# A change to a kernel

A Trainium2 kernel in raw Bass. Each change is traced through the code before it is run; then its result is given, and at the end why.

## The inputs

From the reference program:

~~~python
D_MODEL = 1024
BATCH = 1
SEQ = 256
DEPTH = 1
SB_HEADS = 8
SB_HEAD_DIM = 64
MLA_HEADS = 8
QK_NOPE_DIM = 64
QK_ROPE_DIM = 32
V_HEAD_DIM = 64
Q_LORA_RANK = 256
KV_LORA_RANK = 128
SB_WIDTH = SB_HEADS * SB_HEAD_DIM
MLA_WIDTH = MLA_HEADS * V_HEAD_DIM
D_MIX = SB_WIDTH + MLA_WIDTH
IN_COLS = 3 * SB_WIDTH + Q_LORA_RANK + KV_LORA_RANK + QK_ROPE_DIM
D_FF = 2816
CONV_WIDTH = 3
PLE_DIM = 256
Q_BLOCK = 128
ROPE_THETA = 10000.0
NORM_EPS = 1e-6
MAX_POS_OFFSET = 4096
CHUNK = 64
D_MIX_2 = D_MODEL
C_CONV = D_MIX_2 // 4
CONV_WIDTH_2 = 31
N_HEADS = 8
HEAD_DIM = 64
D_ATT = N_HEADS * HEAD_DIM
D_Q_LAT = 256
D_KV_LAT = 128
IDX_HEADS = 8
IDX_DIM = 64
TOPK_MAX = 256
C_POOL = D_MIX_2 // 4
POOL_WINDOWS = (2, 4, 8, 16)
POOL_GROUP = C_POOL // 4
N_GROUPS = 4
EXPERTS_PER_GROUP = 8
N_EXPERTS = N_GROUPS * EXPERTS_PER_GROUP
D_EXPERT = 512
MOE_BLOCK = 128
EPS = 1e-6
IN_SPLITS = (C_CONV, C_CONV, D_Q_LAT, D_KV_LAT, IDX_HEADS * IDX_DIM, IDX_DIM, IDX_HEADS, C_POOL)
def setup_inputs(seed=0):
    out = dict(first_inputs(seed))
    for name, value in second_inputs(seed + 1).items():
        if name != "x":
            out[name + "_2"] = value
    return out
def setup_inputs(seed=0):
    import zlib
    import numpy as np
    out = dict(_drawn_inputs(seed))
    spreads = {}
    factors = {'conv_b': 6.183,
     'g_ple_gate': 5.526,
     'b_ple_gate': 8.0,
     'norm1_g_2': 8.0,
     'conv_b_2': 52.749,
     'conv_ln_g_2': 8.0,
     'conv_ln_b_2': 50.986,
     'q_norm_g_2': 8.0,
     'kv_norm_g_2': 8.0,
     'w_uq_2': 3.159,
     'w_uk_2': 3.061,
     'pool_scale_2': 5.623,
     'norm2_g_2': 5.33,
     'router_g_b_2': 8.0,
     'router_e_b_2': 8.0}
    for name, (base, spread) in spreads.items():
        noise = np.random.default_rng([zlib.crc32(name.encode()), seed]).standard_normal(out[name].shape)
        drawn = base * np.exp(spread * noise) if base else spread * noise
        out[name] = __import__('jax').numpy.asarray(drawn.astype(out[name].dtype))
    for name, factor in factors.items():
        out[name] = (out[name] * factor).astype(out[name].dtype)
    return out
~~~

## The kernel

This version passes the check below. Parts that the changes do not touch are left out, as marked.

~~~python
import math
import concourse.bass as bass
from concourse import mybir
from contextlib import ExitStack
import numpy as np
F32 = mybir.dt.float32
F32R = mybir.dt.float32r
I32 = mybir.dt.int32
ALU = mybir.AluOpType
ACT = mybir.ActivationFunctionType
AX = mybir.AxisListType
S = 256
NE = 32
RING = 6
SLOT = 4096
EPS = 1e-6
BIG = 1e30
GONE = -3.4e38
OUTSIDE = -3.0e38
COLS = [
    ("g_pre_mix", 8), ("g_q_lat", 2), ("g_kv_lat", 1), ("g_grp", 8), ("g_post_mix", 8), ("g_pre_ffn", 8),
    ("conv_w", 132), ("conv_b", 44), ("g_post_ffn", 8), ("g_ple_gate", 8), ("b_ple_gate", 8), ("g_post_ple", 8),
# ... lines 23 to 25 left out
COL = {}
NCOLS = 0
# ... lines 28 to 30 left out
CONSTS = [("ident", 128), ("ntri", 128), ("ones", 128), ("rcount", 512), ("freq", 1), ("sign", 1), ("rev", 16), ("iota", 32)]
CON = {}
NCON = 0
for _n, _c in CONSTS:
    CON[_n] = (NCON, _c)
    NCON += _c
STREAMS = ["win", "wqkv", "wo", "wup", "wdown", "wple", "wgate", "modw", "win2", "wsm2", "wout2", "exps"]
class Queue:
    def __init__(self, sem, serial=False):
        self.sem, self.count, self.items, self.serial = sem, 0, [], serial
    def __call__(self, fn, *waits, inc=1):
        if self.serial and self.count:
            waits += ((self.sem, self.count),)
        self.items.append((waits, fn, self.sem if inc else None, 1))
        self.count += 1 if inc else 0
        return (self.sem, self.count)
    def dma(self, fn, sem, value, *waits):
        self.items.append((waits, fn, sem, 16))
        return (sem, value)
    def emit(self, eng):
        seen = {}
        def wait(w):
            if w is None:
                return
            if isinstance(w, list):
                for x in w:
                    wait(x)
                return
            sem, v = w
            if v > seen.get(id(sem), 0):
                eng.wait_ge(sem, v)
                seen[id(sem)] = v
        for waits, fn, sem, by in self.items:
            for w in waits:
                wait(w)
            if fn is None:
                continue
            ins = fn(eng)
            if sem is not None:
                ins.then_inc(sem, by)
def build(nc, A, out, dbg=None):
    with ExitStack() as ctx:
        def sb(name, shape, dt=F32):
            return ctx.enter_context(nc.sbuf_tensor(name, shape, dt))
        def sem(name):
            return ctx.enter_context(nc.semaphore(name))
        ring = sb("ring", [128, RING * SLOT])
        xT = sb("xT", [128, 2048])
        hT = sb("hT", [128, 2048])
        sq = sb("sq", [128, 2048])
        yT = sb("yT", [128, 2048])
        with nc.sbuf_tensor("fr", [128, 17408], F32R) as fr:
            pass
        ar = sb("ar", [128, 17408])
        cols = sb("cols", [128, NCOLS])
        con = sb("con", [128, NCON])
        flag = sb("flag", [128, 1], I32)
        rb = sb("rb", [128, 2, S])
        sd = sb("sd", [128, 2, S])
        misc = sb("misc", [128, 384])
        ps = ctx.enter_context(nc.psum_tensor("ps", [128, 8, 512], F32))
        pe, act, dve = (Queue(sem(f"s_{n}")) for n in ("pe", "act", "dve"))
        pool = Queue(sem("s_pool"), serial=True)
        sp = Queue(None)
        s_ring = [sem(f"s_ring{i}") for i in range(RING)]
        s_out = sem("s_out")
        def load(name, dst, src):
            return sp.dma(lambda e: e.dma_start(dst, src), sem(f"s_{name}"), 16)
        def col(name, k=0, n=1):
            o = COL[name][0] + k
            return cols[:, o:o + n]
        def cn(name):
            o, n = CON[name]
            return con[:, o:o + n]
        def tile(buf, k, o=0):
            return buf[:, o + k * S:o + (k + 1) * S]
        def bank(b, lo=0, hi=512):
            return ps[:, b, lo:hi]
        uses = [0] * RING
        freed = [None] * RING
        turn = [0]
        class Slot:
            def __init__(self, src, n):
                i = turn[0] % RING
                turn[0] += 1
                self.i = i
                uses[i] += 1
                dst = ring[:, i * SLOT:i * SLOT + n]
                self.ready = sp.dma(lambda e: e.dma_start(dst, src), s_ring[i], 16 * uses[i], freed[i])
            def ap(self, lo, n):
                return ring[:, self.i * SLOT + lo:self.i * SLOT + lo + n]
            def free(self, token):
                freed[self.i] = token
        def stream(name, j, n=SLOT):
            return Slot(A[name][j][:, 0:n], n)
        read = [None] * 8
        nextb = [0]
        def take():
            b = nextb[0] % 8
            nextb[0] += 1
            return b
        def mm(o, l, r, start, stop, *waits, inc=0):
            return pe(lambda e: e.matmul(o, l, r, start=start, stop=stop, skip_group_check=True), *waits, inc=inc)
        def chain(o, pairs, *waits, first=True):
            n = len(pairs)
            for k, p in enumerate(pairs):
                t = mm(o, p[0], p[1], first and k == 0, k == n - 1, list(waits) if k == 0 else None,
                       p[2] if len(p) > 2 else None, inc=int(k == n - 1))
            return t
        def a_copy(o, i, *w, scale=1.0):
            return act(lambda e: e.activation(o, i, ACT.Copy, scale=scale), *w)
        def a_fn(o, i, f, *w, **kw):
            return act(lambda e: e.activation(o, i, f, **kw), *w)
        def v_copy(o, i, *w):
            return dve(lambda e: e.tensor_copy(o, i), *w)
        def v_tt(o, a, b, op, *w):
            return dve(lambda e: e.tensor_tensor(o, a, b, op), *w)
        def v_ts(o, a, s1, s2, op0, op1, *w):
            if op1 is None:
                return dve(lambda e: e.tensor_scalar(o, a, s1, None, op0), *w)
            return dve(lambda e: e.tensor_scalar(o, a, s1, s2, op0, op1), *w)
        def v_stt(o, a, s, b, op0, op1, *w):
            return dve(lambda e: e.scalar_tensor_tensor(out=o, in0=a, scalar=s, in1=b, op0=op0, op1=op1), *w)
        def p_tt(o, a, b, op, *w):
            return pool(lambda e: e.tensor_tensor(o, a, b, op), *w)
        def dump(name, ap, *waits):
            if dbg is not None:
                tk = sp.dma(lambda e: e.dma_start(dbg[name], ap), sem("sd_" + name), 16, *waits)
                for q in (pe, act, dve, pool):
                    q.items.append(((tk,), None, None, 0))
        d_x = load("x", xT[:, :], A["xT"])
        d_cols = load("cols", cols[:, :], A["cols"])
        d_con = load("con", con[:, :], A["con"])
        pos_i = sq[:, 1024:1024 + S].bitcast(I32)
# ... lines 165 to 168 left out
        t_half = dve(lambda e: e.memset(misc[:, 1:2], 0.0))
        def norm_scale(src, nt, dim, which, *waits):
            t = a_fn(sq[:, 0:nt * S], src, ACT.Square, *waits)
            b = take()
            t = chain(bank(b, 0, S), [(ones, tile(sq, k)) for k in range(nt)], t, read[b], d_con)
            r = rb[:, which, :]
            t = a_fn(sd[:, which, :], bank(b, 0, S), ACT.Sqrt, t, t_eps, bias=eps, scale=1.0 / dim)
            read[b] = t
            return r, dve(lambda e: e.reciprocal(r, sd[:, which, :]), t)
        def apply_norm(dst, src, gain, nt, r, t_r, *waits, at=0):
            out_t = []
            for k in range(nt):
                out_t.append(v_stt(tile(dst, k, at), tile(src, k), gain(k), r, ALU.mult, ALU.mult, t_r, d_cols, *waits))
            return out_t
        class Norm:
            def __init__(self, which, b):
                self.which, self.b, self.n, self.t = which, b, 0, None
                a_fn(misc[:, 2:3], eps, ACT.Sqrt, t_eps)
            def square(self, i, src, *waits):
                return a_fn(sq[:, i * 512:(i + 1) * 512], src, ACT.Square, self.t if i == 0 else None, *waits)
            def add(self, i, tok):
                for n in range(2):
                    k = 2 * i + n
                    self.t = mm(bank(self.b, 0, S), ones, tile(sq, k), k == 0, k == 7, tok, read[self.b] if k == 0 else None,
                                d_con, inc=int(n == 1))
            def end(self):
                r, d = rb[:, self.which, :], sd[:, self.which, :]
                read[self.b] = t = a_fn(d, bank(self.b, 0, S), ACT.Sqrt, self.t, t_eps, bias=eps, scale=1.0 / 1024)
                return r, dve(lambda e: e.reciprocal(r, d), t)
        def residual(src_banks, gain, r, t_r, nb):
            nx = Norm(1, nb)
            out = []
            for i, b in enumerate(src_banks):
                for n in range(2):
                    t = v_stt(tile(yT, 2 * i + n), bank(b, n * S, n * S + S), gain(2 * i + n), r, ALU.mult, ALU.mult, t_r, d_cols)
                read[b] = t
                o, y = xT[:, i * 512:(i + 1) * 512], yT[:, i * 512:(i + 1) * 512]
                t = p_tt(o, o, y, ALU.add, t)
                out.append(t)
                nx.add(i, nx.square(i, o, t))
            return out, nx.end()
# ... lines 210 to 212 left out
        qn, kvn, cosT, sinT, rt = 13824, 14336, 14592, 14848, 15104
        oT = hT
        t_qz = pool(lambda e: e.memset(ar[:, qz:qz + 2048], 0.0))
        R = slice(64, 96)
        pf, kk, an = ar[R, rt:rt + S], ar[R, rt + S:rt + 2 * S], ar[R, rt + 2 * S:rt + 3 * S]
        t = v_copy(pf, pos_i[R, :], d_pos)
        t = v_ts(pf, pf, con[R, CON["freq"][0]:CON["freq"][0] + 1], None, ALU.mult, None, t, d_con)
        t_ang = t
        C1, C2 = 6.28125, float(np.float32(round((2 * math.pi - 6.28125) * 2 ** 21) / 2 ** 21))
        C3 = 2 * math.pi - C1 - C2
        MAGIC = 12582912.0
        t_tab = []
        for name, add, dst in (("sin", 0.0, sinT), ("cos", 0.25, cosT)):
            t = v_ts(kk, pf, 1.0 / (2 * math.pi), add, ALU.mult, ALU.add, t, t_ang)
            t = v_ts(kk, kk, MAGIC, MAGIC, ALU.add, ALU.subtract, t)
            t = v_stt(an, kk, -C1, pf, ALU.mult, ALU.add, t)
            t = v_stt(an, kk, -C2, an, ALU.mult, ALU.add, t)
            t = v_stt(an, kk, -C3, an, ALU.mult, ALU.add, t)
            t = v_ts(an, an, add * 2 * math.pi, 3.1415925, ALU.add, ALU.min, t)
            t = v_ts(an, an, -3.1415925, None, ALU.max, None, t)
            t = a_fn(ar[R, dst:dst + S], an, ACT.Sin, t)
            if name == "sin":
                t = v_ts(ar[R, dst:dst + S], ar[R, dst:dst + S], con[R, CON["sign"][0]:CON["sign"][0] + 1], None,
                         ALU.mult, None, t)
            t_tab.append(t)
        r, t_r = norm_scale(xT[:, :], 8, 1024, 0, d_x)
        th = apply_norm(hT, xT, lambda k: col("g_pre_mix", k), 8, r, t_r)
        def tiles_of(w, m, nt=8, ncol=512, width=128, src=None, toks=None, at=0):
            src, toks = (hT, th) if src is None else (src, toks)
            return [(w.ap(k * ncol + m, width), tile(src, k, at), toks[k]) for k in range(nt)]
        w = stream("win", 0)
        t_q = []
        for j in range(2):
            b = take()
            chain(bank(b, 0, S), tiles_of(w, 256 * j), w.ready, read[b])
            t = chain(bank(b, S, 512), tiles_of(w, 256 * j + 128))
            for lo, hi, par in ((0, 64, 0), (64, 128, 1)):
                dst = ar[lo:hi, qz:qz + 2048].rearrange("p (m e t) -> p m e t", e=2, t=S)[:, 2 * j:2 * j + 2, par, :]
                src = ps[lo:hi, b, :].rearrange("p (m t) -> p m t", t=S)
                t2 = a_copy(dst, src, t, t_qz, scale=0.125)
            read[b] = t2
            t_q.append(t2)
        w.free(t)
        w = stream("win", 1)
# ... lines 257 to 275 left out
        chain(bank(bq, 0, S), tiles_of(w, 0, ncol=448), w.ready, read[bq])
        t1 = chain(bank(bq, S, 512), tiles_of(w, 128, ncol=448))
        chain(bank(bk, 0, S), tiles_of(w, 256, ncol=448), read[bk])
        bkr = take()
        chain(ps[R, bkr, 0:S], tiles_of(w, 384, ncol=448, width=32), read[bkr])
        t2 = chain(ps[R, bkr, S:512], tiles_of(w, 416, ncol=448, width=32))
        w.free(t2)
        lat = yT
        read[bq] = t1 = v_copy(lat[:, 0:512], bank(bq), t1)
        read[bk] = tk = v_copy(lat[:, 512:768], bank(bk, 0, S), t2)
# ... lines 286 to 289 left out
        read[bkr] = tb
        t_kr = v_tt(kr, kr, kr2, ALU.add, ta, tb)
        t_kmr = pool(lambda e: e.tensor_copy(
            ar[R, km:km + 2048].rearrange("p (h t) -> p h t", t=S),
            ar[R, rt:rt + S].rearrange("p (o t) -> p o t", o=1).broadcast_to([32, 8, S])), t_kr)
        def pair(buf, i, n=768):
            return ar[:, buf + (i % 2) * 768:buf + (i % 2) * 768 + n]
        def strict(ap, *w):
            v = ap.rearrange("p (h n) -> p h n", n=384)
            ts = []
            for h in range(2):
                x = v[:, h, :].rearrange("p (c t) -> p c t", t=128)[:, 0:3:2, :]
                ts.append(pool(lambda e, x=x: e.affine_select(out=x, in_=x, pattern=[[0, 2], [1, 128]], base=-1,
                               channel_multiplier=-1, compare_op=ALU.is_ge, fill=0.0), *w))
            return ts
        OB = (6, 7)
        def weighted(i, src, v, t_src, t_vv, obank):
            for par in range(2):
                h = 2 * i + par
                o = ps[64 * par:64 * par + 64, obank, (i % 2) * S:(i % 2) * S + S]
                mm(o, ar[:, v + 64 * h:v + 64 * h + 64], src[:, par * 384:par * 384 + 256], True, False,
                   t_src, t_vv, read[obank] if i % 2 == 0 else None)
                t = mm(o[:, 128:256], ar[:, v + 512 + 64 * h:v + 512 + 64 * h + 64], src[:, par * 384 + 256:par * 384 + 384],
                       False, True, inc=1)
            return t
        def two(b):
            return ps[:, b:b + 2, 0:384]
        def as2(ap):
            return ap.rearrange("p (h n) -> p h n", n=384)
        z_done, c_done, w_done, pv_done, exp_done = {}, {}, {}, {}, {}
# ... lines 320 to 355 left out
        def mod_slot(j):
            w = stream("modw", j)
            b, mb = 4, 5
            for k in range(8):
                q = 32 * (k % 4)
                t = mm(ps[q:q + 32, b, :], ar[:, cond + 32 * k:cond + 32 * k + 32], w.ap(k * 512, 512), k < 4, k >= 4,
                       w.ready, t_c1, read[b], inc=int(k == 7))
            w.free(t)
            p = ar[:, modp:modp + 512]
            read[b] = t = v_copy(p, bank(b), t, t_mod[-2] if len(t_mod) > 1 else None)
            for i in range(4):
                t = mm(ps[:, mb, i:i + 1], p[:, 128 * i:128 * i + 128], ones[:, 0:1], True, True,
                       t, read[mb], inc=int(i == 3))
            t_mod.append(t)
            read[mb] = t = v_tt(mod[:, 4 * j:4 * j + 4], ps[:, mb, 0:4], col("mod_b", 4 * j, 4), ALU.add, t, d_cols)
            t_mod.append(t)
        nones = misc[:, 128:256]
# ... lines 373 to 385 left out
        for j in range(2):
            read[OB[j]] = a_copy(oT[:, 512 * j:512 * j + 512], bank(OB[j]), pv_done[2 * j + 1])
            t_osb.append(read[OB[j]])
        dump("o_sb", oT[:, 0:1024], t_osb)
        nextb[0] = 0
        r, t_r = norm_scale(lat[:, 0:512], 2, 256, 0, t1, t_osb)
        t_qn = apply_norm(ar, lat, lambda k: col("g_q_lat", k), 2, r, t_r, at=qn)
        r, t_r = norm_scale(lat[:, 512:768], 1, 128, 1, tk)
        t_kvn = v_stt(ar[:, kvn:kvn + S], lat[:, 512:768], col("g_kv_lat"), r, ALU.mult, ALU.mult, t_r)
        w = stream("wqkv", 0, 3072)
        SWP, KVU = 768, 2048
        t_qm, t_km = [], []
        for i in range(4):
            b, b2 = take(), take()
            for par in range(2):
                h = 2 * i + par
                chain(ps[0:96, b, par * S:par * S + S],
                      [(w.ap(k * 1024 + 96 * h, 96), tile(ar, k, qn), t_qn[k]) for k in range(2)], w.ready, read[b])
                t = chain(ps[R, b2, par * S:par * S + S],
                          [(w.ap(k * 1024 + SWP + 32 * h, 32), tile(ar, k, qn)) for k in range(2)], read[b2])
            q2 = ar[:, qm + 512 * i:qm + 512 * i + 512]
            tq1 = a_copy(q2[0:64, :], ps[0:64, b, :], t)
            x1 = q2[R, :].rearrange("p (h t) -> p h t", t=S)
            o = rt + 2 * S
# ... lines 410 to 413 left out
            tb = v_tt(x2, ps[R, b2, :].rearrange("p (h t) -> p h t", t=S), sb_, ALU.mult, t,
                      t_qm[-1] if t_qm else t_kr)
            read[b], read[b2] = ta, tb
            t_qm.append(v_tt(x1, x1, x2, ALU.add, ta, tb))
        for i in range(4):
            b = take()
            for par in range(2):
                h = 2 * i + par
                t = chain(ps[0:64, b, par * S:par * S + S], [(w.ap(KVU + 64 * h, 64), ar[:, kvn:kvn + S], t_kvn)], read[b])
            read[b] = a_copy(ar[0:64, km + 512 * i:km + 512 * i + 512], ps[0:64, b, :], t)
            t_km.append(read[b])
        t_vm = []
        for j in range(2):
            b = take()
            t = chain(bank(b), [(ar[:, kvn + 128 * j:kvn + 128 * j + 128], w.ap(KVU + 512, 512))], read[b])
            read[b] = v_copy(ar[:, vm + 512 * j:vm + 512 * j + 512], bank(b), t)
            t_vm.append(read[b])
        w.free(t)
        def softmax_heads(score_pair, mask_pair, scale, v, t_vv, bufs, small):
            sbuf, pbuf = bufs
            turned, done = {}, {}
            ptok = {}
            def part1(i):
# ... lines 437 to 442 left out
                t1 = dve(lambda e: e.tensor_reduce(m[:, 0:2], s2[:, :, 0:128], AX.X, ALU.max), t, ptok.get(i - 2))
                t2 = dve(lambda e: e.tensor_reduce(m[:, 2:4], s2[:, :, 128:384], AX.X, ALU.max), t)
                t3 = v_ts(m[:, 4:8], m[:, 0:4], -scale, None, ALU.mult, None, t1, t2)
                te = []
                for par in range(2):
                    for lo, hi, c in ((0, 128, par), (128, 384, 2 + par)):
                        x = s[:, par * 384 + lo:par * 384 + hi]
                        te.append(a_fn(x, x, ACT.Exp, t3, bias=m[:, 4 + c:5 + c], scale=scale,
                                       accum_out=m[:, 8 + c:9 + c]))
                t4 = dve(lambda e: e.reciprocal(m[:, 12:16], m[:, 8:12]), te)
                tn = []
                for par in range(2):
                    for lo, hi, c in ((0, 128, par), (128, 384, 2 + par)):
                        x = s[:, par * 384 + lo:par * 384 + hi]
                        tn.append(v_ts(x, x, m[:, 12 + c:13 + c], None, ALU.mult, None, t4))
                ptok[i] = tn
            def part2(i):
                b = 4
                s = pair(sbuf, i)
                for par in range(2):
                    for n, lo in ((0, 0), (1, 128), (2, 256)):
                        x = s[:, par * 384 + lo:par * 384 + lo + 128]
                        o = ps[:, b + par, n * 128:n * 128 + 128]
                        t = pe(lambda e, x=x, o=o: e.transpose(o, x, ident), ptok[i], read[b], read[b + 1],
                               inc=int(par == 1 and n == 2))
                turned[i] = t
                p = pair(pbuf, i)
                read[b] = read[b + 1] = a_copy(as2(p), two(b), t, done.get(i - 2))
                return read[b]
            for i in range(6):
# ... lines 473 to 480 left out
        def mla_scores(i, b):
            for par in range(2):
                h = 2 * i + par
                q, k = qm + S * h, km + S * h
                mm(ps[:, b + par, 0:128], ar[0:96, q:q + 128], ar[0:96, k:k + 128], True, True,
                   t_qm, t_km, t_kmr, read[b], read[b + 1])
                t = mm(ps[:, b + par, 128:384], ar[0:96, q + 128:q + 256], ar[0:96, k:k + 256], True, True, inc=1)
            return t
        def mla_mask(i, b, s, t, t_free):
            t = a_copy(as2(s), two(b), t, t_free)
            read[b] = read[b + 1] = t
            ts = []
            for par in range(2):
                x = s[:, par * 384:par * 384 + 384].rearrange("p (c t) -> p c t", t=128)[:, 0:3:2, :]
                ts.append(pool(lambda e, x=x: e.affine_select(out=x, in_=x, pattern=[[0, 2], [-1, 128]], base=0,
                               channel_multiplier=1, compare_op=ALU.is_ge, fill=OUTSIDE), t))
            return ts
        small = misc[:, 16:48]
        done = softmax_heads(mla_scores, mla_mask, 96 ** -0.5, vm, t_vm, (sA, wT), small)
        t_om = []
        for j in range(2):
            read[OB[j]] = a_copy(oT[:, 1024 + 512 * j:1024 + 512 * j + 512], bank(OB[j]), done[2 * j + 1])
            t_om.append(read[OB[j]])
        dump("o_mla", oT[:, 1024:2048], t_om)
        nextb[0] = 0
        r, t_r = norm_scale(oT[:, 0:1024], 4, 512, 0, t_osb)
        tg = apply_norm(hT, hT, lambda k: col("g_grp", k), 4, r, t_r)
        r, t_r = norm_scale(oT[:, 1024:2048], 4, 512, 1, t_om)
        for k in range(4, 8):
            tg.append(v_stt(tile(hT, k), tile(hT, k), col("g_grp", k), r, ALU.mult, ALU.mult, t_r))
        def project(name, src, toks, norm=None):
            banks, ts, sqd = [], [], None
            for j in range(2):
                w = stream(name, j)
                for i in range(2):
                    b = take()
                    chain(bank(b, 0, S), tiles_of(w, 256 * i, src=src, toks=toks), w.ready, read[b])
                    t = chain(bank(b, S, 512), tiles_of(w, 256 * i + 128, src=src, toks=toks))
                    banks.append(b)
                    ts.append(t)
                    if norm is not None:
                        if sqd is not None:
                            norm.add(2 * j + i - 1, sqd)
                        sqd = norm.square(2 * j + i, bank(b), t)
                w.free(t)
            if norm is not None:
                norm.add(3, sqd)
            return banks, ts
        nm = Norm(0, 7)
        banks, ts = project("wo", hT, tg, nm)
        r, t_r = nm.end()
        t_x, (r, t_r) = residual(banks, lambda k: col("g_post_mix", k), r, t_r, 6)
        dump("x1", xT[:, :], t_x)
        th = apply_norm(hT, xT, lambda k: col("g_pre_ffn", k), 8, r, t_r)
        XH, XL, FH, FL, WP = 0, 2048, 4096, 9728, 15360
        def split(src, hi, lo, on_act, *waits):
            t = a_copy(hi, src, *waits) if on_act else v_copy(hi, src, *waits)
            return v_tt(lo, src, hi.bitcast(F32), ALU.subtract, t)
        wp_n, wp_free = [0], [None, None]
        def weight_parts(src, *waits):
            i = wp_n[0] % 2
            wp_n[0] += 1
            h, l = fr[:, WP + 1024 * i:WP + 1024 * i + 512], fr[:, WP + 1024 * i + 512:WP + 1024 * i + 1024]
            return i, h, l, split(src, h, l, True, wp_free[i], *waits)
        tx = []
        for k in range(8):
            tx.append(split(tile(hT, k), tile(fr, k, XH), tile(fr, k, XL), True, th[k], tg))
        t_f = []
        FB = (0, 1, 4, 5)
        conv_prev = [None, None]
        for j in range(11):
            w = stream("wup", j)
            bufs = []
            bs = [FB[(2 * j + half) % 4] for half in range(2)]
            for k in range(8):
                i, wh, wl, t_w = weight_parts(w.ap(512 * k, 512), w.ready)
                for m in range(4):
                    o, c = bank(bs[m // 2], (m % 2) * S, (m % 2) * S + S), slice(128 * m, 128 * m + 128)
                    xh, xl = tile(fr, k, XH), tile(fr, k, XL)
                    mm(o, wh[:, c], xh, k == 0 and m % 2 == 0, False, t_w, tx[k], read[bs[m // 2]])
                    mm(o, wh[:, c], xl, False, False)
                    t = mm(o, wl[:, c], xh, False, k == 7, inc=int(m == 3))
                wp_free[i] = t
            w.free(t)
            for half in range(2):
                b = bs[half]
                o = 1024 * (j % 2) + 512 * half
                yu = []
                for i in range(2):
                    f = 2 * j + i + 22 * half
                    y, u = yT[:, o + S * i:o + S * i + S], ps[:, b, S * i:S * i + S]
                    t1 = a_fn(y, u, ACT.Identity, t, conv_prev[j % 2], d_cols, scale=col("conv_w", 88 + f),
                              bias=col("conv_b", f))
                    yu.append((f, y, u))
                t2 = [t1, t1]
                for d in (1, 2):
                    for i, (f, y, u) in enumerate(yu):
                        t2[i] = v_stt(y[:, d:S], u[:, 0:S - d], col("conv_w", 44 * (2 - d) + f), y[:, d:S],
                                      ALU.mult, ALU.add, t2[i])
                t1 = t2
                read[b] = t1
                bufs.append((yT[:, o:o + 512], t1))
            (g, tg_), (v, tv_) = bufs
            t1 = a_fn(g, g, ACT.Gelu_apprx_tanh, tg_)
            t1 = v_tt(g, g, v, ALU.mult, t1, tv_)
            t1 = split(g, fr[:, FH + 512 * j:FH + 512 * j + 512], fr[:, FL + 512 * j:FL + 512 * j + 512], True, t1)
            conv_prev[j % 2] = t1
            t_f += [t1, t1]
        DB = (4, 5, 6, 7)
        nm, sqd = Norm(0, 0), []
        for j in range(6):
            nk = 4 if j < 5 else 2
            w = stream("wdown", j, nk * 1024)
            for k in range(nk):
                f = 4 * j + k
                fh, fl = tile(fr, f, FH), tile(fr, f, FL)
                for m in range(8):
                    if m % 4 == 0:
                        i, wh, wl, t_w = weight_parts(w.ap(k * 1024 + 128 * m, 512), w.ready)
                    o, c = ps[:, DB[m // 2], (m % 2) * S:(m % 2) * S + S], slice(128 * (m % 4), 128 * (m % 4) + 128)
                    mm(o, wh[:, c], fh, f == 0 and m % 2 == 0, False, t_w, t_f[f], read[DB[m // 2]])
                    mm(o, wh[:, c], fl, False, False)
                    t = mm(o, wl[:, c], fh, False, f == 21, inc=int(m % 4 == 3 or (f == 21 and m % 2 == 1)))
                    if m % 4 == 3:
                        wp_free[i] = t
                    if f == 21 and m % 2 == 1:
                        sqd.append(nm.square(m // 2, bank(DB[m // 2]), t))
            w.free(t)
        for i in range(4):
            nm.add(i, sqd[i])
        r, t_r = nm.end()
        t_x, (r, t_r) = residual(DB, lambda k: col("g_post_ffn", k), r, t_r, 1)
        dump("x2", xT[:, :], t_x)
        th = apply_norm(hT, xT, lambda k: col("g_ple_gate", k), 8, r, t_r)
        pT, eT = 0, 512
        d_p = sp.dma(lambda e: e.dma_start(ar[:, pT:pT + 512], A["pT"]), sem("s_p"), 16, t)
        w = stream("wple", 0, 2048)
        nextb[0] = 0
        t_e = []
        for i in range(4):
            b = take()
            for n in range(2):
                t = chain(bank(b, n * S, n * S + S), [(w.ap(k * 1024 + 256 * i + 128 * n, 128), tile(ar, k, pT)) for k in range(2)],
                          w.ready, d_p, read[b])
            read[b] = a_copy(ar[:, eT + 512 * i:eT + 512 * i + 512], bank(b), t)
            t_e.append(read[b])
        w.free(t)
        nm = Norm(0, 5)
        banks, ts, sqd, tts = [], [], None, []
        for j in range(2):
            w = stream("wgate", j)
            for i in range(2):
                b = take() % 4
                chain(bank(b, 0, S), tiles_of(w, 256 * i), w.ready, read[b])
                t = chain(bank(b, S, 512), tiles_of(w, 256 * i + 128))
                c = 2 * j + i
                for n in range(2):
                    t1 = a_fn(tile(yT, 2 * c + n), bank(b, n * S, n * S + S), ACT.Sigmoid, t, bias=col("b_ple_gate", 2 * c + n))
                read[b] = t1
                y = yT[:, 512 * c:512 * c + 512]
                t1 = v_tt(y, y, ar[:, eT + 512 * c:eT + 512 * c + 512], ALU.mult, t1, t_e[c])
                tts.append(t1)
                if sqd is not None:
                    nm.add(c - 1, sqd)
                sqd = nm.square(c, y, t1)
# ... lines 646 to 649 left out
        for i in range(4):
            for n in range(2):
                k = 2 * i + n
                t = v_stt(tile(yT, k), tile(yT, k), col("g_post_ple", k), r, ALU.mult, ALU.mult, t_r, tts)
            o, y = xT[:, i * 512:(i + 1) * 512], yT[:, i * 512:(i + 1) * 512]
            t = p_tt(o, o, y, ALU.add, t)
            t_x.append(t)
            nx.add(i, nx.square(i, o, t))
        r_x = nx.end()
        dump("x3", xT[:, :], t_x)
        def modulated(part_scale, part_shift, gain, r_x):
            gc = misc[:, 320:328]
            t_g = v_stt(gc, mod[:, 8 * part_scale:8 * part_scale + 8], 1.0, col(gain, 0, 8), ALU.add, ALU.mult, t_mod)
            r, t_r = r_x
            th = apply_norm(hT, xT, lambda k: gc[:, k:k + 1], 8, r, t_r, t_g)
            o = []
            for k in range(8):
                o.append(v_ts(tile(hT, k), tile(hT, k), mod[:, 8 * part_shift + k:8 * part_shift + k + 1], None, ALU.add, None, th[k]))
            return o
        up, cacc, ctmp = 0, 576, 1088
# ... lines 670 to 676 left out
        t_z3 = pool(lambda e: e.memset(ar[:, pu:pu + 2176], 0.0), t_x)
        th = modulated(1, 0, "norm1_g", r_x)
        w = stream("win2", 0)
        bv, bg = take(), take()
        chain(bank(bv, 0, S), tiles_of(w, 0), w.ready, read[bv])
        chain(bank(bv, S, 512), tiles_of(w, 128))
        chain(bank(bg, 0, S), tiles_of(w, 256), read[bg])
        t = chain(bank(bg, S, 512), tiles_of(w, 384))
        w.free(t)
        read[bg] = tg = a_fn(ar[:, ctmp:ctmp + 512], bank(bg), ACT.Sigmoid, t, t_x)
        upad = ar[:, up:up + 572].rearrange("p (c t) -> p c t", t=286)
        read[bv] = t_u = v_tt(upad[:, :, 30:286], bank(bv).rearrange("p (c t) -> p c t", t=S),
                              ar[:, ctmp:ctmp + 512].rearrange("p (c t) -> p c t", t=S), ALU.mult, tg, t, t_z)
        cbuf = [sA + 512 * i for i in range(6)]
        cv = ar[:, cacc:cacc + 512]
        t_cp = {}
        for c in range(2):
            t_ca = a_fn(ar[:, cacc + S * c:cacc + S * c + S], upad[:, c, 0:S], ACT.Identity, t_u, d_cols,
                        scale=col("conv_k2", 31 * c), bias=col("conv_b2", c))
        def taps(lo, hi):
            t = t_ca
            for k in range(lo, hi):
                o = ar[:, cbuf[k % 6]:cbuf[k % 6] + 512]
                for c in range(2):
                    t = a_fn(o[:, S * c:S * c + S], upad[:, c, k:k + S], ACT.Copy, t_cp.get(k - 6), scale=col("conv_k2", 31 * c + k))
                t_cp[k] = p_tt(cv, cv, o, ALU.add, t)
            return t_cp[hi - 1]
        taps(1, 9)
        w = stream("win2", 1)
        t_qi = []
        for j in range(2):
            b = take()
            chain(bank(b, 0, S), tiles_of(w, 256 * j), w.ready, read[b])
            t = chain(bank(b, S, 512), tiles_of(w, 256 * j + 128))
            read[b] = a_copy(ar[:, qi + 512 * j:qi + 512 * j + 512], bank(b), t)
            t_qi.append(read[b])
        w.free(t)
        taps(9, 17)
        w = stream("win2", 2)
        bq, bk = take(), take()
        chain(bank(bq, 0, S), tiles_of(w, 0), w.ready, read[bq])
        t1 = chain(bank(bq, S, 512), tiles_of(w, 128))
        chain(bank(bk, 0, S), tiles_of(w, 256), read[bk])
        t = chain(bank(bk, S, 512), tiles_of(w, 384))
        w.free(t)
        read[bq] = t1 = a_copy(yT[:, 0:512], bank(bq), t1)
        tk = a_copy(yT[:, 512:768], bank(bk, 0, S), t)
        a_copy(ar[0:64, kiz:kiz + S], ps[0:64, bk, S:512], t, t_z2)
        read[bk] = t_ki = a_copy(ar[64:128, kiz + S:kiz + 512], ps[64:128, bk, S:512], t, t_z2)
        taps(17, 25)
        w = stream("win2", 3, 8 * 264)
        b = take()
        chain(bank(b, 0, S), tiles_of(w, 0, ncol=264), w.ready, read[b])
        t = chain(bank(b, S, 512), tiles_of(w, 128, ncol=264))
        puv = ar[:, pu:pu + 544].rearrange("p (c t) -> p c t", t=272)
        read[b] = t_pu = a_copy(puv[:, :, 16:272], bank(b).rearrange("p (c t) -> p c t", t=S), t, t_z3)
        b = take()
        for j in range(2):
            t = chain(ps[:, b, 8 * j:8 * j + 8],
                      [(hT[:, k * S + 128 * j:k * S + 128 * j + 128], w.ap(k * 264 + 256, 8), th[k]) for k in range(8)], read[b])
        w.free(t)
        wi = misc[:, 336:352]
        read[b] = t_wi = a_copy(wi, ps[:, b, 0:16], t)
        tcv = taps(25, 31)
        def pview(o, c):
            return ar[:, o:o + 272 * c].rearrange("p (c t) -> p c t", t=272)
        t2 = p_tt(pview(p2, 2)[:, :, 16:272], puv[:, :, 16:272], puv[:, :, 15:271], ALU.add, t_pu)
        t4 = p_tt(pview(p4, 2)[:, :, 16:272], pview(p2, 2)[:, :, 16:272], pview(p2, 2)[:, :, 14:270], ALU.add, t2)
        q4 = pview(p4, 2)[:, 1:2, :]
        t8 = p_tt(pview(p8, 1)[:, :, 16:272], q4[:, :, 16:272], q4[:, :, 12:268], ALU.add, t4)
        q8 = pview(p8, 1)
        t16 = p_tt(pview(p16, 1)[:, :, 16:272], q8[:, :, 16:272], q8[:, :, 8:264], ALU.add, t8)
        rc = CON["rcount"][0]
        tpm = []
        for lo, src, c in ((0, p2, 0), (64, p4, 0), (0, p8, 1), (64, p16, 1)):
            o = ar[lo:lo + 64, pmx + S * c:pmx + S * c + S]
            s_ = ar[lo:lo + 64, src + 16:src + 272]
            tpm.append(p_tt(o, s_, con[lo:lo + 64, rc + S * c:rc + S * c + S], ALU.mult, t16, d_con))
        pmv = ar[:, pmx:pmx + 512].rearrange("p (c t) -> p c t", t=S)
        t_pm = p_tt(pmv, pmv, puv[:, :, 16:272], ALU.subtract, tpm)
        r, t_r = norm_scale(yT[:, 0:512], 2, 256, 0, t1)
        t_cq = apply_norm(ar, yT, lambda k: col("q_norm", k), 2, r, t_r, at=cqn)
        r, t_r = norm_scale(yT[:, 512:768], 1, 128, 1, tk)
        t_ckv = v_stt(ar[:, ckvn:ckvn + S], yT[:, 512:768], col("kv_norm"), r, ALU.mult, ALU.mult, t_r)
        nextb[0] = 0
        t_sc = None
        t_relu = {}
        for i in range(4):
            b = 2 * (i % 2)
            for par in range(2):
                m = qi + S * i
                mm(ps[:, b + par, 0:128], ar[:, m:m + 128], ar[:, kiz + S * par:kiz + S * par + 128], True, True,
                   t_qi, t_ki, read[b], read[b + 1])
                t = mm(ps[:, b + par, 128:384], ar[:, m + 128:m + 256], ar[:, kiz + S * par:kiz + S * par + 256], True, True, inc=1)
            rl = ar[:, rel + 768 * (i % 2):rel + 768 * (i % 2) + 768]
            t = a_fn(as2(rl), two(b), ACT.Relu, t, t_relu.get(i - 2))
            read[b] = read[b + 1] = t
            for par in range(2):
                h = 2 * i + par
                tn = []
                for lo, hi, c in ((0, 128, 0), (128, 384, 1)):
                    o = ar[:, score + lo:score + hi]
                    x = rl[:, par * 384 + lo:par * 384 + hi]
                    s_ = wi[:, 8 * c + h:8 * c + h + 1]
# ... lines 781 to 803 left out
        UQ, UK, UV, RW = 0, 1024, 2048, 2560
# ... lines 805 to 832 left out
        def dsa_scores(i, b):
            for par in range(2):
                q = qabs + S * (2 * i + par)
                mm(ps[:, b + par, 0:128], ar[:, q:q + 128], ar[:, ckvn:ckvn + 128], True, True,
                   t_qa, t_ckv, read[b], read[b + 1])
                t = mm(ps[:, b + par, 128:384], ar[:, q + 128:q + 256], ar[:, ckvn:ckvn + 256], True, True, inc=1)
            return t
        def dsa_mask(i, b, s, t, t_free):
            m2 = ma.rearrange("p (o n) -> p o n", o=1).broadcast_to([128, 2, 384])
            t = v_tt(as2(s), two(b), m2, ALU.add, t, t_free, t_ma, tcv)
            read[b] = read[b + 1] = t
            return t
        t_mix = []
        def conv_norm():
            b = 6
            t = chain(bank(b, 0, S), [(ones, tile(ar, k, cacc)) for k in range(2)], tcv, read[b])
            read[b] = t = a_copy(rb[:, 0, :], bank(b, 0, S), t, t_cq, scale=1.0 / 256)
            tds = [v_tt(tile(ar, c, cacc), tile(ar, c, cacc), rb[:, 0, :], ALU.subtract, t) for c in range(2)]
            r, t_r = norm_scale(ar[:, cacc:cacc + 512], 2, 256, 1, tds, t_ckv)
            tds = [v_tt(tile(ar, c, cacc), tile(ar, c, cacc), r, ALU.mult, t_r) for c in range(2)]
            for c in range(2):
                t_mix.append(a_fn(tile(yT, c), tile(ar, c, cacc), ACT.Silu, tds[c], t_cq, t_ckv,
                                  scale=col("ln_g", c), bias=col("ln_b", c)))
            dump("y_conv", yT[:, 0:512], t_mix)
# ... lines 857 to 867 left out
        read[b] = t_p
# ... lines 869 to 883 left out
        th = modulated(4, 3, "norm2_g", r_x)
# ... lines 885 to 891 left out
        read[b] = t = v_tt(lg, ps[:, b, 0:72].rearrange("p (j n) -> p j n", n=36), rbias, ALU.add, t, done[3], tt)
        def alloc(n):
            nonlocal go
            o = ar[:, go:go + 2 * n].rearrange("p (j n) -> p j n", n=n)
            go += 2 * n
            return o
        go = 80
        def rmax(x, t):
            m = alloc(1)
            return m, dve(lambda e: e.tensor_reduce(m[:, :, 0], x, AX.X, ALU.max), t)
        def bc(m, n):
            return m.broadcast_to([128, 2, n])
        def softmax_small(x, n, t):
            m, t = rmax(x, t)
            d = alloc(n)
            t = v_tt(d, x, bc(m, n), ALU.subtract, t)
            t = a_fn(d, d, ACT.Exp, t)
            s_ = alloc(1)
            t1 = dve(lambda e: e.tensor_reduce(s_[:, :, 0], d, AX.X, ALU.add), t)
            t1 = dve(lambda e: e.reciprocal(s_, s_), t1)
            return d, v_tt(d, d, bc(s_, n), ALU.mult, t1)
        def first_max(p, n, t):
            m, t = rmax(p, t)
            k = alloc(n)
            t1 = v_tt(k, p, bc(m, n), ALU.is_equal, t)
            rv = cn("rev")[:, 0:n].rearrange("p (o n) -> p o n", o=1).broadcast_to([128, 2, n])
            t1 = v_tt(k, k, rv, ALU.mult, t1)
            m2, t1 = rmax(k, t1)
            return m, k, v_tt(k, k, bc(m2, n), ALU.is_equal, t1)
# ... lines 921 to 940 left out
        t1 = v_tt(den, m1, m2, ALU.add, t)
        t1 = dve(lambda e: e.reciprocal(den, den), t1)
        t1 = v_tt(den, den, gmax, ALU.mult, t1)
        msk = alloc(8)
        t_msk = v_tt(msk, oh1, oh2, ALU.add, t)
        t2 = v_tt(oh1, oh1, bc(m1, 8), ALU.mult, t, t_msk)
        t3 = v_tt(oh2, oh2, bc(m2, 8), ALU.mult, t, t_msk)
        t2 = v_tt(oh1, oh1, oh2, ALU.add, t2, t3)
        t2 = v_tt(oh1, oh1, bc(den, 8), ALU.mult, t2, t1)
        G = alloc(32)
        M = alloc(32)
# ... lines 952 to 982 left out
        for lo, hi in ((0, 4), (4, 32)):
# ... lines 984 to 990 left out
        read[rk] = t
# ... lines 992 to 998 left out
        YB = (4, 5, 6, 7)
# ... lines 1000 to 1065 left out
        def add_experts(t):
            tt = []
            for i, b in enumerate(YB):
                for n in range(2):
                    k = 2 * i + n
                    tt.append(v_stt(tile(xT, k), bank(b, n * S, n * S + S), mod[:, 40 + k:41 + k], tile(xT, k),
                                    ALU.mult, ALU.add, t, t_mod))
                read[b] = tt[-1]
            return tt
# ... lines 1075 to 1078 left out
        def overflow(pe, act, dve, sp):
            uses, freed, turn = [0] * RING, [None] * RING, [0]
            def slot(j):
                i = turn[0] % RING
                turn[0] += 1
                uses[i] += 1
                dst = ring[:, i * SLOT:(i + 1) * SLOT]
                return i, sp.dma(lambda e: e.dma_start(dst, A["exps"][j]), o_ring[i], 16 * uses[i], freed[i])
            def omm(o, l, r, start, stop, *waits, inc=0):
                return pe(lambda e: e.matmul(o, l, r, start=start, stop=stop, skip_group_check=True), *waits, inc=inc)
            rd = [None] * 8
            gT, grow, gbc, oa, sl = 1024, 1536, 2048, 2560, 4608
# ... lines 1091 to 1150 left out
            def run(e):
                if mine is not sp:
                    pass
                e.wait_ge(*t_flag)
                reg = e.alloc_register()
                e.reg_load(reg, flag[0:1, 0:1])
                with e.If_ne(reg, 0):
                    for s_, n in ends:
                        e.wait_ge(s_, n)
                    over.emit(e)
                    e.wait_ge(*t_end)
# ... lines 1162 to 1171 left out
        def _(e):
            sp.emit(e)
            e.wait_ge(s_out, total)
        @block.tensor
        def _(e):
            pe.emit(e)
        @block.vector
        def _(e):
            dve.emit(e)
        @block.scalar
        def _(e):
            act.emit(e)
        @block.gpsimd
        def _(e):
            pool.emit(e)
def _feat(a):
    t, k = a.shape
    return np.ascontiguousarray(a.T.reshape(k // 128, 128, t).transpose(1, 0, 2).reshape(128, -1))
def _rows(w):
    k, n = w.shape
    return w.reshape(k // 128, 128, n).transpose(1, 0, 2)
def _slots(parts):
    out = np.zeros((len(parts), 128, SLOT), np.float32)
    for i, w in enumerate(parts):
        x = _rows(w).reshape(128, -1)
        out[i, :, :x.shape[1]] = x
    return out
def lay_out(I):
    L = {k: np.asarray(v) for k, v in I.items()}
# ... lines 1201 to 1203 left out
    A = {}
# ... lines 1205 to 1207 left out
    def c128(v):
        return v.reshape(-1, 128).T
# ... lines 1210 to 1230 left out
        for half in range(2):
# ... lines 1232 to 1267 left out
        lo = 64 * (g % 2)
# ... lines 1269 to 1279 left out
def kernel(**inputs):
# ... lines 1281 to 1284 left out
    for name, a in lay_out(inputs).items():
        a = np.ascontiguousarray(a)
        arrays[f"in_{name}"] = a
        aps[name] = nc.dram_tensor(f"in_{name}", a.shape, mybir.dt.from_np(a.dtype), kind="ExternalInput").ap()
    out = nc.dram_tensor("out_0", (128, 2048), F32, kind="ExternalOutput").ap()
# ... lines 1290 to 1294 left out
~~~

## The check

Each version is built for the chip and then run in the instruction-level simulator with its race detector on. The run must end, and the outputs must be finite and agree with the reference within bounds. A version can fail by a data race, a semaphore race, a deadlock, NaN or inf, wrong values, a read of memory that it has not written, or a refusal by the build. The simulator fills memory that was never written with NaN and refuses most reads of bytes that still belong to an earlier tile. The race detector takes semaphore waits and drains, with what follows from them, as order. Queue order serves between TensorE's matmuls and transposes, except in the row-tile case below; on another engine it does not order a compute instruction's write after an earlier compute instruction's read, whatever the distance. It also counts as data races, when nothing orders them, two engines on one PSUM bank and 32-partition quadrant, reads included; two matmuls from different row tiles of one tiling mode into one bank and quadrant; and two Pool instructions in which different Q7 cores both read or both write the same 16 partitions, the cores being counted from each operand's start partition. A wait on an engine's compute instruction covers its earlier compute instructions. Most reads of SBUF or PSUM bytes last written under another tensor's name are refused, padding included.

## Change 1, to the kernel above

~~~diff
--- before.py
+++ after.py
@@ -76,6 +76,8 @@
             return ctx.enter_context(nc.semaphore(name))
         ring = sb("ring", [128, RING * SLOT])
         xT = sb("xT", [128, 2048])
+        with nc.sbuf_tensor("fr_h", [128, 2048], F32R) as fr_h:
+            pass
         hT = sb("hT", [128, 2048])
         sq = sb("sq", [128, 2048])
         yT = sb("yT", [128, 2048])
@@ -533,27 +535,56 @@
         dump("x1", xT[:, :], t_x)
         th = apply_norm(hT, xT, lambda k: col("g_pre_ffn", k), 8, r, t_r)
         XH, XL, FH, FL, WP = 0, 2048, 4096, 9728, 15360
-        def split(src, hi, lo, on_act, *waits):
-            t = a_copy(hi, src, *waits) if on_act else v_copy(hi, src, *waits)
-            return v_tt(lo, src, hi.bitcast(F32), ALU.subtract, t)
-        wp_n, wp_free = [0], [None, None]
-        def weight_parts(src, *waits):
-            i = wp_n[0] % 2
+        def split(src, hi, lo, low, *waits):
+            t = a_copy(hi, src, *waits)
+            return low(lo, src, hi.bitcast(F32), ALU.subtract, t)
+        wp_n, wp_free = [0], [None] * 4
+        def weight_parts(src, low, *waits):
+            i = wp_n[0] % 4
             wp_n[0] += 1
-            h, l = fr[:, WP + 1024 * i:WP + 1024 * i + 512], fr[:, WP + 1024 * i + 512:WP + 1024 * i + 1024]
-            return i, h, l, split(src, h, l, True, wp_free[i], *waits)
+            buf, o = (fr, WP + 1024 * i) if i < 2 else (fr_h, 1024 * (i - 2))
+            h, l = buf[:, o:o + 512], buf[:, o + 512:o + 1024]
+            return i, h, l, split(src, h, l, low, wp_free[i], tx if i >= 2 else None, *waits)
         tx = []
         for k in range(8):
-            tx.append(split(tile(hT, k), tile(fr, k, XH), tile(fr, k, XL), True, th[k], tg))
+            tx.append(split(tile(hT, k), tile(fr, k, XH), tile(fr, k, XL), v_tt, th[k], tg))
         t_f = []
         FB = (0, 1, 4, 5)
         conv_prev = [None, None]
+        def activate(j, bs, t):
+            bufs = []
+            for half in range(2):
+                b, o, yu = bs[half], 1024 * (j % 2) + 512 * half, []
+                for i in range(2):
+                    f = 2 * j + i + 22 * half
+                    y, u = yT[:, o + S * i:o + S * i + S], ps[:, b, S * i:S * i + S]
+                    t1 = a_fn(y, u, ACT.Identity, t, conv_prev[j % 2], d_cols, scale=col("conv_w", 88 + f),
+                              bias=col("conv_b", f))
+                    yu.append((f, y, u, t1))
+                t2 = [x[3] for x in yu]
+                yield
+                for d in (1, 2):
+                    for i, (f, y, u, _) in enumerate(yu):
+                        t2[i] = v_stt(y[:, d:S], u[:, 0:S - d], col("conv_w", 44 * (2 - d) + f), y[:, d:S],
+                                      ALU.mult, ALU.add, t2[i])
+                    if d == 1:
+                        yield
+                read[b] = t2
+                bufs.append((yT[:, o:o + 512], t2))
+            (g, tg_), (v, tv_) = bufs
+            t1 = a_fn(g, g, ACT.Gelu_apprx_tanh, tg_)
+            yield
+            t1 = p_tt(g, g, v, ALU.mult, t1, tv_)
+            yield
+            t1 = split(g, fr[:, FH + 512 * j:FH + 512 * j + 512], fr[:, FL + 512 * j:FL + 512 * j + 512], p_tt, t1)
+            conv_prev[j % 2] = t1
+            t_f.extend([t1, t1])
+        behind = None
         for j in range(11):
             w = stream("wup", j)
-            bufs = []
             bs = [FB[(2 * j + half) % 4] for half in range(2)]
             for k in range(8):
-                i, wh, wl, t_w = weight_parts(w.ap(512 * k, 512), w.ready)
+                i, wh, wl, t_w = weight_parts(w.ap(512 * k, 512), p_tt if k % 4 == 3 else v_tt, w.ready)
                 for m in range(4):
                     o, c = bank(bs[m // 2], (m % 2) * S, (m % 2) * S + S), slice(128 * m, 128 * m + 128)
                     xh, xl = tile(fr, k, XH), tile(fr, k, XL)
@@ -561,31 +592,12 @@
                     mm(o, wh[:, c], xl, False, False)
                     t = mm(o, wl[:, c], xh, False, k == 7, inc=int(m == 3))
                 wp_free[i] = t
+                if behind is not None and k >= 1:
+                    next(behind, None)
             w.free(t)
-            for half in range(2):
-                b = bs[half]
-                o = 1024 * (j % 2) + 512 * half
-                yu = []
-                for i in range(2):
-                    f = 2 * j + i + 22 * half
-                    y, u = yT[:, o + S * i:o + S * i + S], ps[:, b, S * i:S * i + S]
-                    t1 = a_fn(y, u, ACT.Identity, t, conv_prev[j % 2], d_cols, scale=col("conv_w", 88 + f),
-                              bias=col("conv_b", f))
-                    yu.append((f, y, u))
-                t2 = [t1, t1]
-                for d in (1, 2):
-                    for i, (f, y, u) in enumerate(yu):
-                        t2[i] = v_stt(y[:, d:S], u[:, 0:S - d], col("conv_w", 44 * (2 - d) + f), y[:, d:S],
-                                      ALU.mult, ALU.add, t2[i])
-                t1 = t2
-                read[b] = t1
-                bufs.append((yT[:, o:o + 512], t1))
-            (g, tg_), (v, tv_) = bufs
-            t1 = a_fn(g, g, ACT.Gelu_apprx_tanh, tg_)
-            t1 = v_tt(g, g, v, ALU.mult, t1, tv_)
-            t1 = split(g, fr[:, FH + 512 * j:FH + 512 * j + 512], fr[:, FL + 512 * j:FL + 512 * j + 512], True, t1)
-            conv_prev[j % 2] = t1
-            t_f += [t1, t1]
+            behind = activate(j, bs, t)
+        for _ in behind:
+            pass
         DB = (4, 5, 6, 7)
         nm, sqd = Norm(0, 0), []
         for j in range(6):
@@ -596,7 +608,7 @@
                 fh, fl = tile(fr, f, FH), tile(fr, f, FL)
                 for m in range(8):
                     if m % 4 == 0:
-                        i, wh, wl, t_w = weight_parts(w.ap(k * 1024 + 128 * m, 512), w.ready)
+                        i, wh, wl, t_w = weight_parts(w.ap(k * 1024 + 128 * m, 512), p_tt if k == 3 and m else v_tt, w.ready)
                     o, c = ps[:, DB[m // 2], (m % 2) * S:(m % 2) * S + S], slice(128 * (m % 4), 128 * (m % 4) + 128)
                     mm(o, wh[:, c], fh, f == 0 and m % 2 == 0, False, t_w, t_f[f], read[DB[m // 2]])
                     mm(o, wh[:, c], fl, False, False)
~~~

### Trace

1. The diff, hunk by hunk.
 - Hunk 1 adds `fr_h`, [128, 2048] F32R, opened and closed just before `hT`.
 - Hunk 2 gives `split` an engine argument `low`. `weight_parts` goes from 2 to 4 slots, with slots 2 and 3 in `fr_h`. `tx` now passes `v_tt`. The generator `activate` is new: banks 0, 1, 4, 5, `yT`, FH/FL, two `p_tt` steps. Weight lows go to Pool when `k % 4 == 3`.
 - Hunk 3 adds `next(behind, None)` for k >= 1, removes the inline convolution, and adds a final `for _ in behind: pass`.
 - Hunk 4 sends the down-projection low to Pool when k == 3 and m is non-zero.

2. Memory of `fr_h`. It is released at once, so `hT` takes the same 8192 bytes per partition, the way `fr` and `ar` pair up. Slot 2 is fr_h[0:1024] and slot 3 is fr_h[1024:2048]. Slots 0 and 1 end at 15360 + 2048 = 17408, the end of `fr`. Everything written as `fr_h` is read as `fr_h`, `hi.bitcast(F32)` included. `hT` is next read after `apply_norm(hT, xT, ... "g_ple_gate")` rewrites all eight tiles under its own name. No bytes are read under a foreign name.

3. Does an `fr_h` write overtake a reader of `hT`? Use 2 (j=0, k=2) is slot 2, and its ACT copy waits `tx if i >= 2`, eight DVE tokens. Each DVE subtract waited for its ACT copy, so both readers of every hT tile are done. The low half waits for that ACT copy and inherits the order. The matmuls of "wo" read the older hT, and the normalization that overwrote it came behind them. In the other direction, the g_ple_gate `apply_norm` waits `t_r`, which runs reciprocal, ACT sqrt, the `nx` matmuls, and so all earlier PE instructions. The alias is ordered both ways.

4. Slot reuse. Uses run 0 to 87 in up and 88 to 131 in down, slot = use mod 4. In up, k=3 and k=7 are always slot 3. `wp_free[i] = t` has inc at m == 3. The next ACT copy waits for it, Pool or DVE waits for ACT, and PE waits for `t_w`. `w.free(t)` uses the k=7 matmul, which follows PE waits on every low of that ring slot, Pool's included. The Pool operands are SBUF only, and g, v, FH and FL are SBUF as well, so the rule that GpSimd cannot touch PSUM is kept.

5. Generator count. The yields are two in half 0, two in half 1, one after Gelu and one after the product: six, so a seventh `next` finishes it. Calls at k = 1..7 are seven. So `read[b]`, `conv_prev` and `t_f` for trip j are set inside trip j+1. Trip j+2 reuses the same banks and sees `read[b]`, now a list of two tokens, which `wait` unrolls. `conv_prev[j % 2]` for j is set in trip j-1 and read in trip j+1. `t_f` stays in order, 22 entries before down starts.

6. Bank sharing between ACT and VectorE in `activate`. The removed code had `t2 = [t1, t1]`, with t1 the second Identity, so VectorE started only after both ACT reads of the bank. The new code has `t2 = [x[3] for x in yu]`, so the first `v_stt` (i=0, d=1) waits only for the Identity of i=0. The Identity of i=1 reads `ps[:, b, 256:512]`, the same bank on all four quadrants. The Trainium skill's PSUM page says any two different engines on one bank and quadrant at once collide, two reads at disjoint columns included. Does another wait cover the second Identity?

7. Middle trips, j = 1, with `behind` for j=0.
 - At k=1, `next` emits both Identities of bank 0.
 - At k=2, `weight_parts` emits an ACT copy later on the ACT queue, and a `v_tt` waiting for it on DVE. Then `next` emits the d=1 `v_stt` pair behind that wait. A wait on an ACT instruction covers earlier ones, so both Identities are finished.
 - At k=3, `next` emits the d=2 pair and then both Identities of bank 1. At k=4, 4 % 4 = 0, so the low is again `v_tt`, behind an ACT copy later than these Identities, and then d=1 of half 1 follows.
 
 The Pool lows fall at k=3 and k=7, neither of them in a gap that needs cover. Trips 1 to 10 therefore order the pair through the interleaved weight subtract.

8. The last trip. `behind = activate(10, [0, 1], t)` is made after j=10, and `for _ in behind: pass` runs it with no `weight_parts` between yields. FB[20 % 4] = 0 and FB[21 % 4] = 1, so the banks are 0 and 1. With A the ACT count of the last copy (k=7):
 - ACT: Identity f=20 on bank 0 columns 0:256 gives A+1; Identity f=21 on bank 0 columns 256:512 gives A+2.
 - DVE: `v_stt` for f=20 reads `u[:, 0:255]` of bank 0 and waits ACT >= A+1.
 
 DVE's earlier work cannot hold a wait for A+2: the k=7 low is on Pool, and the generator for j=9 closed earlier, its last DVE instruction older still. ACT runs f=21 right behind f=20, while VectorE may begin on A+1. The two readers of bank 0 have no edge. Half 1 repeats this on bank 1 with f=42 and f=43. A half-1 start cannot repair half 0, whose instructions are already on the queue.

9. Could something after d=1 matter as an order the other way? ACT's f=21 Identity waits only for `t`, `conv_prev[0]` and `d_cols`, none of which depends on the f=20 `v_stt`. So neither direction is ordered.

10. The rest, briefly. Gelu waits both `t2` tokens of the gate half, and the product waits Gelu and `tv_`. The FH copy waits Pool, and FL follows it. Down matmuls on banks 4 and 5 wait `read[4]` and `read[5]` from j=9. `Norm(0, 0)` on bank 0 waits `read[0]` from j=10. In down, the Pool low at k=3, m=4 sits behind an ACT copy. No second fault appears.

11. Weighing. Values would be right if the timing were kind, and nothing deadlocks. The single fault is certain in its missing edge: in the drained generator for j=10, ACT's second Identity and VectorE's first tap both touch PSUM bank 0. The check counts two engines on one bank and quadrant as a data race, reads included. The forecast is a data race there.

Verdict before the run: it fails with a data race (chance of passing: 5 in 100).

### Result

The version failed with a data race.

~~~text
PsumBankConflict: PSUM bank conflict (core 0): DVE READ(ps) and the earlier Activation READ(ps) both use PSUM bank 0, partitions 0-31, and nothing orders them: the earlier instruction is Activation instruction #239 and engine DVE is only synchronized with Activation instructions through #238.
Prior Instruction I-11164 : ACT Activation out=[dt.float32@yT_set+256:[[2048, 128], [1, 256]]] in=[dt.float32@ps_set+256:[[4096, 128], [1, 256]], dt.float32@cols_set+188:[[432, 128], [1, 1]], dt.float32@cols_set+144:[[432, 128], [1, 1]], 0] func=ActivationFunctionType.Identity  update:S[s_act]++1
Current Instruction I-9478 : DVE TensorScalarPtr wait:S[s_act]>=238 out=[dt.float32@yT_set+1:[[2048, 128], [1, 255]]] in=[dt.float32@ps_set:[[4096, 128], [1, 255]], dt.float32@cols_set+99:[[432, 128], [1, 1]], dt.float32@yT_set+1:[[2048, 128], [1, 255]]] op0=AluOpType.mult reverse0=False op1=AluOpType.add reverse1=False apply_transpose=False is_tensor_scalar_addr=False is_scalar_tensor_tensor=True is_tensor_tensor_scan=False negate_second_output=False  update:S[s_dve]++1
~~~

## Trying a fix

Step 8 found this: in the drained j=10 generator, #239 is the f=21 Identity, reading bank 0 from `ps_set+256`, while VectorE's f=20 tap waits only `s_act` >= 238. `t2 = [x[3] for x in yu]` dropped the edge; both halves need the second Identity's token.

~~~diff
--- before.py
+++ after.py
@@ -562,5 +562,5 @@
                               bias=col("conv_b", f))
                     yu.append((f, y, u, t1))
-                t2 = [x[3] for x in yu]
+                t2 = [t1, t1]
                 yield
                 for d in (1, 2):
~~~

After the inner loop `t1` is the second Identity's token, so both first taps of a half wait for both ACT reads of its bank, in half 0 and half 1 and in every trip. The token is already issued, so no deadlock or count change follows. Values and slots stay as they were. The remaining risk is a fault behind j=10, in the down-projection, the final Pool steps or the later reuse of `hT`; the recount shows none. Chance of passing: 93 in 100.

The patched version passed the check.

The run confirms that the second Identity's token closes the bank 0 gap and that nothing behind it fails the check; the patched version was not run on a chip. It cures the fault. In the drain it gives up the overlap of a half's first tap with its second Identity, which shared one bank; in trips 1 to 10 the interleaved subtract already ruled that overlap out. The rest of the change stays. The one line serves both halves, so no other place needs mending.

## Why change 1 failed

The Trainium skill's PSUM page gives the rule: two engines may not use one PSUM bank and quadrant at once, reads included. Before the change, `t2 = [t1, t1]` kept both taps behind both Identities.

A run on a chip could go wrong if the reads overlap in time: the skill reports collisions, error 1004 and mostly wrong data, for such reads at disjoint columns. This kernel was not run on a chip.

The trace in hindsight. Steps 6 to 8 decided it: the narrowed wait, the cover in trips 1 to 10, and its absence in the drain.

Step 8 is false in its count. It says "Identity f=20 on bank 0 columns 0:256 gives A+1", with A as the k=7 copy. The seventh `next`, at k=7, queues the ACT copy into FH for j=9 after that copy, so the two Identities are A+2 and A+3, and the tap waits for A+2. The missing edge is unchanged.

The failing run names the half-0 pair alone. The same gap in half 1 follows from the code, and the patched version closes both with one line. No deciding step rested on left-out lines.

To carry over. When another engine's wait is narrowed from the last of several accesses that one engine makes to a PSUM bank and quadrant to an earlier one of them, check every place the code runs, above all a final drain of a generator where interleaved instructions no longer supply the missing order.
